# A change to a kernel

A Trainium2 kernel in Tile. Each change is traced through the code before it is run; then its result is given, and at the end why.

## The inputs

From the reference program:

~~~python
D_MODEL = 1024
BATCH = 1
SEQ = 512
DEPTH = 2
D_FF = 2816
EPS = 1e-6
FOURIER_GROUPS = 8
FOURIER_GROUP_DIM = 128
FOURIER_WIDTH = FOURIER_GROUPS * FOURIER_GROUP_DIM
DIL_PAIRS = ((128, 1), (512, 4), (2048, 16))
DIL_HEADS_PER_GROUP = 2
DIL_HEAD_DIM = 64
DIL_HEADS = DIL_HEADS_PER_GROUP * len(DIL_PAIRS)
DIL_WIDTH = DIL_HEADS * DIL_HEAD_DIM
DIL_OUT_WIDTH = DIL_HEADS_PER_GROUP * DIL_HEAD_DIM
DIFF_HEADS = 4
DIFF_HEAD_DIM = 64
DIFF_QK_WIDTH = DIFF_HEADS * 2 * DIFF_HEAD_DIM
DIFF_V_DIM = 2 * DIFF_HEAD_DIM
DIFF_V_WIDTH = DIFF_HEADS * DIFF_V_DIM
SUBLN_EPS = 1e-5
Q_BLOCK = 128
IN_WIDTH = FOURIER_WIDTH + 3 * DIL_WIDTH + 2 * DIFF_QK_WIDTH + DIFF_V_WIDTH
N_BRANCHES = 3
NUM_BUCKETS = 32
MAX_DISTANCE = 1024
N_BIAS_HEADS = DIL_HEADS + DIFF_HEADS
NEG_INF = -1e30
kernel_name = "hybrid_gated_fourier_dilated_diff_encoder"
_drawn_inputs = setup_inputs
def setup_inputs(seed: int = 0) -> dict:
    key = jax.random.key(seed)
    ks = jax.random.split(key, 26)
    def nrm(k, shape, fan_in):
        return jax.random.normal(k, shape, jnp.float32) * (fan_in ** -0.5)
    def gain(k, shape):
        return 1.0 + 0.05 * jax.random.normal(k, shape, jnp.float32)
    L = DEPTH
    return {
        "x": jax.random.normal(ks[0], (BATCH, SEQ, D_MODEL), jnp.float32),
        "g_ffn1": gain(ks[1], (L, D_MODEL)),
        "w_ffn1_gate": nrm(ks[2], (L, D_MODEL, D_FF), D_MODEL),
        "w_ffn1_up": nrm(ks[3], (L, D_MODEL, D_FF), D_MODEL),
        "w_ffn1_down": nrm(ks[4], (L, D_FF, D_MODEL), D_FF),
        "g_mix": gain(ks[5], (L, D_MODEL)),
        "w_in": nrm(ks[6], (L, D_MODEL, IN_WIDTH), D_MODEL),
        "w_gate": nrm(ks[7], (L, D_MODEL, N_BRANCHES * D_MODEL), D_MODEL),
        "b_gate": 0.02 * jax.random.normal(ks[8], (L, N_BRANCHES * D_MODEL), jnp.float32),
        "w_br_a": nrm(ks[9], (L, FOURIER_WIDTH, D_MODEL), FOURIER_WIDTH),
        "w_br_b": nrm(ks[10], (L, DIL_OUT_WIDTH, D_MODEL), DIL_OUT_WIDTH),
        "w_br_c": nrm(ks[11], (L, DIFF_V_WIDTH, D_MODEL), DIFF_V_WIDTH),
        "w_out": nrm(ks[12], (L, D_MODEL, D_MODEL), D_MODEL),
        "lam_q1": 0.1 * jax.random.normal(ks[13], (L, DIFF_HEAD_DIM), jnp.float32),
        "lam_k1": 0.1 * jax.random.normal(ks[14], (L, DIFF_HEAD_DIM), jnp.float32),
        "lam_q2": 0.1 * jax.random.normal(ks[15], (L, DIFF_HEAD_DIM), jnp.float32),
        "lam_k2": 0.1 * jax.random.normal(ks[16], (L, DIFF_HEAD_DIM), jnp.float32),
        "subln_g": gain(ks[17], (L, DIFF_V_DIM)),
        "rel_bias": 0.5 * jax.random.normal(ks[18], (NUM_BUCKETS, N_BIAS_HEADS), jnp.float32),
        "g_ffn2": gain(ks[19], (L, D_MODEL)),
        "w_ffn2_gate": nrm(ks[20], (L, D_MODEL, D_FF), D_MODEL),
        "w_ffn2_up": nrm(ks[21], (L, D_MODEL, D_FF), D_MODEL),
        "w_ffn2_down": nrm(ks[22], (L, D_FF, D_MODEL), D_FF),
        "g_final": gain(ks[23], (D_MODEL,)),
    }
def setup_inputs(seed=0):
    import zlib
    import numpy as np
    out = dict(_drawn_inputs(seed))
    spreads = {}
    factors = {'b_gate': 8.0, 'lam_q1': 3.32, 'lam_k1': 2.879, 'lam_q2': 3.246, 'lam_k2': 3.84}
    for name, (base, spread) in spreads.items():
        noise = np.random.default_rng([zlib.crc32(name.encode()), seed]).standard_normal(out[name].shape)
        drawn = base * np.exp(spread * noise) if base else spread * noise
        out[name] = __import__('jax').numpy.asarray(drawn.astype(out[name].dtype))
    for name, factor in factors.items():
        out[name] = (out[name] * factor).astype(out[name].dtype)
    return out
~~~

## The kernel

This version passes the check below. Parts that the changes do not touch are left out, as marked.

~~~python
import math
from collections import deque
from contextlib import ExitStack
import numpy as np
import concourse.bass as bass
import concourse.tile as tile
from concourse import mybir
from concourse._compat import with_exitstack
F32 = mybir.dt.float32
F32R = mybir.dt.float32r
AF = mybir.ActivationFunctionType
ALU = mybir.AluOpType
P = 128
S = 512
D = 1024
KD = D // P
DFF = 2816
NF = DFF // P
DEPTH = 2
NTB = S // P
EPS = 1e-6
SUBLN_EPS = 1e-5
NDIL = 2
NDIFF = 4
UNITS_IN_FLIGHT = 4
GATES_AHEAD = 4
HEAD_US = 6.0
BUCKETS = 32
MAXDIST = 1024
NEG = -1e30
FGROUPS = ((0, 8), (8, 16), (16, 22))
OH_DIFF, OH_D1, OH_D4, OH_D16, OH_N = 0, 1024, 2048, 2304, 2560
def _bucket(rel):
    half = BUCKETS // 2
    exact = half // 2
    n = np.abs(rel)
    nf = np.maximum(n, 1).astype(np.float32)
    large = exact + (
        np.log(nf / np.float32(exact)) / np.float32(math.log(MAXDIST / exact)) * np.float32(half - exact)
    ).astype(np.int32)
    large = np.minimum(large, half - 1)
    return np.where(rel > 0, half, 0) + np.where(n < exact, n, large)
def _onehot():
    oh = np.zeros((BUCKETS + 1, OH_N), np.float32)
    def put(col, rel, valid):
        if valid:
            oh[int(_bucket(np.array(rel))), col] = 1.0
        else:
            oh[BUCKETS, col] = 1.0
# ... lines 50 to 71 left out
class Estimate:
    def __init__(self):
        self.time = self.ready = 0.0
    def pe(self, us):
        self.time += us
        self.ready = self.time + 0.1
    def engine(self, raw, fixed, each):
        return _Engine(self, raw, fixed, each)
class _Engine:
    def __init__(self, est, raw, fixed, each):
        self.est, self.raw, self.fixed, self.each, self.free = est, raw, fixed, each, 0.0
    def __getattr__(self, name):
        call = getattr(self.raw, name)
        def issue(out, *args, **kwargs):
            n = 1
            for d in out.shape[1:]:
                n *= d
            self.free = max(self.free, self.est.ready) + self.fixed + n * self.each
            self.est.ready = self.free + 0.1
            return call(out, *args, **kwargs)
        return issue
@with_exitstack
def encoder_kernel(ctx: ExitStack, tc: tile.TileContext, I: dict, out: bass.AP):
    nc = tc.nc
    T = nc.tensor
    cpool = ctx.enter_context(tc.tile_pool(name="consts", bufs=1))
    xpool = ctx.enter_context(tc.tile_pool(name="x", bufs=1))
    pairs = ctx.enter_context(tc.tile_pool(name="pairs", bufs=21))
    xspool = ctx.enter_context(tc.tile_pool(name="xs", bufs=KD))
    wpool = ctx.enter_context(tc.tile_pool(name="w", bufs=3))
    tpool = ctx.enter_context(tc.tile_pool(name="t", bufs=6))
    npool = ctx.enter_context(tc.tile_pool(name="n", bufs=1))
    spool = ctx.enter_context(tc.tile_pool(name="s", bufs=4))
    psum = ctx.enter_context(tc.tile_pool(name="ps", bufs=8, space=bass.MemoryType.PSUM))
    dram = ctx.enter_context(tc.tile_pool(name="dr", bufs=1, space=bass.MemoryType.DRAM))
    est = Estimate()
    V, A = est.engine(nc.vector, 0.07, 1.04e-3), est.engine(nc.scalar, 0.2, 0.83e-3)
    G = est.engine(nc.gpsimd, 0.2, 2.4e-3)
    uid = [0]
    def nm(s):
        uid[0] += 1
        return f"{s}{uid[0]}"
    def pair(dtype=F32R, shape=(2, 512)):
        return pairs.tile([P, *shape], dtype, tag="pair", name=nm("pr"))
    def xpair():
        return xspool.tile([P, 2, 512], F32R, tag="xs", name=nm("xs"))
    def tmp():
        return tpool.tile([P, 512], F32, tag="t", name=nm("t"))
    def tma():
        return tpool.tile([P, 512], F32, tag="ta", name=nm("ta"), bufs=8)
    def acc():
        return psum.tile([P, 512], F32, tag="acc", name=nm("acc"))
    def small(n, tag):
        return spool.tile([P, n], F32, tag=tag, name=nm(tag))
    def f(ap):
        return ap.bitcast(F32)
    def split(hi, lo, src):
        A.activation(hi, src, AF.Copy)
        V.tensor_tensor(lo, src, f(hi), op=ALU.subtract)
    def beside(*args, **kwargs):
        t = est.ready
        A.activation(*args, **kwargs)
        est.ready = t
    def splits(parts, at):
        ready = []
        for (hi, lo, src), t in zip(parts, at):
            est.ready = t
            A.activation(hi, src, AF.Copy)
            ready.append(est.ready)
        for (hi, lo, src), t in zip(parts, ready):
            est.ready = t
            V.tensor_tensor(lo, src, f(hi), op=ALU.subtract)
    def mm(ps, w, xx, start, stop, us):
        T.matmul(ps, w, xx, start=start, stop=stop)
        est.pe(us)
    def mm3(ps, w, xx, start, stop, us=0.228):
        mm(ps, w[1], xx[0], start, False, us)
        mm(ps, w[0], xx[1], False, False, us)
        mm(ps, w[0], xx[0], False, stop, us)
    class Op:
        def __init__(self, src, nb, body, sums=False):
            self.src, self.nb, self.body, self.sums = src, nb, body, sums
            self.w, self.done, self.at = None, False, 0.0
        def parts(self, n):
            return [wpool.tile([P, 896], F32R, tag=t, name=nm(t), bufs=4)[:, :n] for t in ("whi", "wlo")]
        def raw(self):
            return wpool.tile([P, 1024], F32, tag="raw", name=nm("raw"), bufs=4)
# ... lines 159 to 195 left out
        def weights(self):
            if self.w is None:
                deque(self.load(), 0)
            return self.w
# ... lines 200 to 202 left out
    later = deque()
    def push(src, nb, body, sums=False):
        op = Op(src, nb, body, sums)
        ops.append(op)
        return op
    def spawn(gen, at=0.0):
        c = [at, gen]
        chains.append(c)
        return c
    def advance(c):
        est.ready = c[0]
        try:
            wait = next(c[1])
            c[0] = est.ready + wait
        except StopIteration:
            chains.remove(c)
# ... lines 219 to 235 left out
    def step():
        ready = [c for c in chains if c[0] <= est.time]
        if ready:
            advance(min(ready, key=lambda c: c[0]))
        elif not fill():
            est.time = min(c[0] for c in chains)
    def until(op):
        while not op.done:
            step()
    def drain():
        while ops or running[0]:
            step()
    def finish(c):
        while c in chains:
            advance(c)
    def run(gens, inflight, at=0.0):
        gens = deque(gens)
        active = []
        while gens or active:
            active = [c for c in active if c in chains]
            if gens and len(active) < inflight:
                active.append(spawn(gens.popleft(), max(at, est.time)))
            elif active:
                step()
    def wk(w, k, n=P):
        per = w[0][0].shape[1] // n
        i, k = divmod(k, per)
        return w[i][0][:, k * n:(k + 1) * n], w[i][1][:, k * n:(k + 1) * n]
    def hl(p):
        return p[:, 0], p[:, 1]
    def project(ps, w, xs, k0=0, first=True, last=True):
        for k in range(len(xs)):
            mm3(ps, wk(w, k0 + k), xs[k], first and k == 0, last and k == len(xs) - 1)
            yield
    def seven(te, to, share):
        sh, sl, a = pair(), pair(), pair()
# ... lines 272 to 276 left out
        sh, sl, a = (t.rearrange("p a (b c) -> p (a b) c", b=2) for t in (sh, sl, a))
# ... lines 278 to 291 left out
        return ((a[:, 0], a[:, 3]), (a[:, 1], b[:, 0]), (a[:, 2], b[:, 1]),
                *((sh[:, i], sl[:, i]) for i in range(4)))
    SEVEN = ((0, 0), (5, 5), (4, 3), (3, 4), (2, 6), (6, 2), (1, 1))
    def sevenfold(po, w, xs, first, last):
        for m, (ww, xx) in enumerate(zip(w, xs)):
            for i, (wi, xi) in enumerate(SEVEN):
                mm3(po[i // 2][:, i % 2 * 256:i % 2 * 256 + 256], (ww[0][:, wi], ww[1][:, wi]), xx[xi],
                    first and m == 0 and i % 2 == 0, last and m == len(xs) - 1 and (i % 2 == 1 or i == 6), 0.12)
                if i % 2:
                    yield
    vecs = cpool.tile([P, I["vecs"].shape[1]], F32, name="vecs")
    nc.sync.dma_start(vecs, I["vecs"])
    x = xpool.tile([P, KD, S], F32, name="x")
    ident = cpool.tile([P, P], F32, name="ident")
    ones = cpool.tile([P, 1], F32, name="ones")
    V.memset(ones, 1.0)
    ones_r = cpool.tile([P, P], F32R, name="ones_r")
    V.tensor_copy(ones_r, ones.to_broadcast([P, P]))
    mhalf = cpool.tile([P, 4], F32, name="mhalf")
    V.memset(mhalf, -0.5)
    halfb = cpool.tile([P, DEPTH * 24], F32, name="halfb")
    cosf = cpool.tile([P, P], F32, name="cosf")
    VEC_G, VEC_B, VEC_SUB = 0, (3 * DEPTH + 1) * KD, (3 * DEPTH + 1) * KD + DEPTH * 24
    def gain(i, k):
        return vecs[:, VEC_G + i * KD + k:VEC_G + i * KD + k + 1]
    def rstd_cols(sq, scale, eps, tag):
        ss = acc()
        for c in range(NTB):
            mm(ss[:, c:c + 1], sq[:, c * P:(c + 1) * P], ones, True, True, 0.21)
        return rstd(ss, NTB, scale, eps, tag)
    def rstd(ss, n, scale, eps, tag):
        v = small(4, tag + "v")
        V.tensor_scalar(v[:, :n], ss[:, :n], scale, eps, op0=ALU.mult, op1=ALU.add)
        r = small(4, tag + "r")
        G.tensor_tensor(r[:, :n], v[:, :n], mhalf[:, :n], op=ALU.pow)
        return r[:, :n]
    def diagonals(cols):
        n = cols.shape[1]
        ch = spool.tile([P, 4], F32R, tag="ch", name=nm("ch"))
        cl = small(4, "cl")
        split(ch[:, :n], cl[:, :n], cols)
        dg = pair()
        for i, c in enumerate((f(ch), cl)):
            V.tensor_tensor(dg[:, i, :n * P].rearrange("p (c q) -> p c q", c=n),
                            ident.unsqueeze(1).to_broadcast([P, n, P]),
                            c[:, :n].unsqueeze(2).to_broadcast([P, n, P]), op=ALU.mult)
        return dg
    def bcast(dg, n=NTB):
        ps = acc()
        mm(ps[:, :n * P], ones_r, dg[:, 1, :n * P], True, False, 0.054 * n)
        mm(ps[:, :n * P], ones_r, dg[:, 0, :n * P], False, True, 0.054 * n)
        return ps
    class Norm:
        def __init__(self, i):
            self.i, self.xs = i, [None] * KD
            self.n = 0
            self.chain = self.rows = None
            self.late = deque()
        def pairs(self, k):
            p = xpair()
            beside(p[:, 0], x[:, k, :], AF.Copy, scale=gain(self.i, k))
            V.scalar_tensor_tensor(p[:, 1], x[:, k, :], gain(self.i, k), f(p[:, 0]),
                                   op0=ALU.mult, op1=ALU.subtract)
            self.xs[k] = hl(p)
        def square(self, k):
            if self.n == 0:
                self.sum = npool.tile([P, 512], F32, tag="sum", name=nm("sum"))
                beside(self.sum, x[:, k, :], AF.Square)
            else:
                sq = tmp()
                beside(sq, x[:, k, :], AF.Square)
                V.tensor_add(self.sum, self.sum, sq)
            self.n += 1
            if self.n == KD:
                self.chain = spawn(self.stats(), min(est.ready, est.time + 6.0))
        def stats(self):
            self.cols = rstd_cols(self.sum, 1.0 / D, EPS, "nr")
            yield 2.0
            dg = diagonals(self.cols)
            yield 2.0
            ps = bcast(dg)
            self.rows = npool.tile([P, 512], F32, tag="rows", name=nm("rows"))
            A.activation(self.rows, ps, AF.Copy)
        def block(self, k):
            self.pairs(k)
            self.square(k)
        def ready(self):
            finish(self.chain)
        def flush(self):
            while self.late:
                self.late.popleft()()
        def then(self, act):
            def wait():
                while self.rows is None:
                    yield 0.2
                self.flush()
            if self.rows is not None and not self.late:
                act()
                return
            self.late.append(act)
            if len(self.late) == 1:
                spawn(wait(), est.time)
# ... lines 394 to 396 left out
    class LastNorm:
        def __init__(self):
            self.sum = [None, None]
        def block(self, k, half):
            cs = slice(half * 256, half * 256 + 256)
            sq = tmp()
            A.activation(sq[:, :256], x[:, k, cs], AF.Square)
            A.activation(x[:, k, cs], x[:, k, cs], AF.Copy, scale=gain(3 * DEPTH, k))
            if k == 0:
                self.sum[half] = npool.tile([P, 256], F32, tag="sum", name=nm("sum"))
                V.tensor_copy(self.sum[half], sq[:, :256])
            elif k < KD - 1:
                V.tensor_add(self.sum[half], self.sum[half], sq[:, :256])
            else:
                spawn(self.finish(half, (self.sum[half], sq)), est.ready)
        def finish(self, half, parts):
            ss = acc()
            for c in range(2):
                for i, sq in enumerate(parts):
                    mm(ss[:, c:c + 1], sq[:, c * P:(c + 1) * P], ones, i == 0, i == 1, 0.21)
            dg = diagonals(rstd(ss, 2, 1.0 / D, EPS, "nr"))
            yield 1.2
# ... lines 419 to 424 left out
    def ffn(l, which, norm, nxt):
        wg, wu, wd = (I[f"w_ffn{which}_{n}"][l] for n in ("gate", "up", "down"))
        wq = I[f"w_ffn{which}_quad"][l]
        hs = [None] * NF
        forms = [j < FGROUPS[-1][0] for j in range(NF)]
        share = []
        def tile_ops(j):
            pg = []
            def gate(w):
                pg.append(acc())
                yield from project(pg[0], w, norm.xs)
            def up(w):
                pu = acc()
                yield from project(pu, w, norm.xs)
                def act():
# ... lines 440 to 445 left out
                    V.tensor_mul(b, b, c)
                    if not forms[j]:
                        h = pair()
                        split(h[:, 0], h[:, 1], b)
                        hs[j] = hl(h)
                    else:
                        hs[j] = b
                        e = j - j % 2
                        if any(j in g[:1] for g in FGROUPS):
                            share.clear()
                        if hs[e] is not None and hs[e + 1] is not None:
                            hs[e] = seven(hs[e], hs[e + 1], share)
                norm.then(act)
            push(wg[j], KD, gate)
            push(wu[j], KD, up)
        def down_ops(o, f0, f1, half=None):
            po = []
            cs = slice(0, 512) if half is None else slice(half * 256, half * 256 + 256)
            us = 0.228 if half is None else 0.12
            def part(a0, a1):
                def body(w):
                    if a0 == f0:
                        po.append(acc())
                    for k in range(a0, a1):
                        mm3(po[0][:, cs], wk(w, k - a0), [t[:, cs] for t in hs[k]], k == f0, k == f1 - 1, us)
                        yield
                    if a1 == f1:
                        V.scalar_tensor_tensor(x[:, o, cs], po[0][:, cs], 0.5, x[:, o, cs],
                                               op0=ALU.mult, op1=ALU.add)
                        if half is not None:
                            nxt.block(o, half)
                        elif f1 == NF:
# ... lines 478 to 480 left out
        def quad_ops(o, f0, f1):
            po = []
            def part(a0, a1):
                def body(w):
                    if a0 == f0:
                        po.extend(acc() for _ in range(4))
                    yield from sevenfold(po, w, [hs[k] for k in range(a0, a1, 2)], a0 == f0, a1 == f1)
                    if a1 == f1:
                        later.append(lambda: combine(po, o))
                push(wq[o // 2][:, a0 * 256:a1 * 256], 2 * (a1 - a0), body, True)
            for a0 in range(f0, f1, 4):
                part(a0, min(a0 + 4, f1))
        def combine(po, o):
            p1, p6, p7, p5, p3, p4, p2 = (po[i // 2][:, i % 2 * 256:i % 2 * 256 + 256] for i in range(7))
            h1, vu, c2, c1 = tmp()[:, :256], tmp(), tmp(), tmp()
            v, u = vu[:, :256], vu[:, 256:]
            A.activation(h1, p1, AF.Copy, scale=0.5)
            V.scalar_tensor_tensor(v, p6, 0.5, h1, op0=ALU.mult, op1=ALU.subtract)
            V.scalar_tensor_tensor(u, p7, 0.5, v, op0=ALU.mult, op1=ALU.add)
            V.scalar_tensor_tensor(c2.rearrange("p (t c) -> p t c", t=2),
                                   p5.unsqueeze(1).to_broadcast([P, 2, 256]), 0.5,
                                   vu.rearrange("p (t c) -> p t c", t=2), op0=ALU.mult, op1=ALU.add)
            V.scalar_tensor_tensor(c2[:, :256], p3, 0.5, c2[:, :256], op0=ALU.mult, op1=ALU.add)
            V.tensor_add(x[:, o + 1, :], x[:, o + 1, :], c2)
            V.scalar_tensor_tensor(c1[:, 256:], p4, 0.5, u, op0=ALU.mult, op1=ALU.subtract)
            V.scalar_tensor_tensor(c1[:, :256], p2, 0.5, h1, op0=ALU.mult, op1=ALU.add)
            V.tensor_add(x[:, o, :], x[:, o, :], c1)
        downs = deque()
        for f0, f1 in FGROUPS:
# ... lines 510 to 513 left out
            if forms[f0]:
                downs.extend((o, f0, f1) for o in range(0, KD, 2))
        for half in (0, 1) if isinstance(nxt, LastNorm) else (None,):
            for o in range(KD):
                down_ops(o, f0, f1, half)
    skewed = []
    def bias_tables():
        rel = cpool.tile([BUCKETS + 1, 10], F32, name="rel")
        V.memset(rel[BUCKETS:BUCKETS + 1, :], NEG)
        nc.sync.dma_start(rel[:BUCKETS, :], I["rel_bias"])
        vecd = dram.tile([10, OH_N], F32, name="vecd")
        for c in range(OH_N // 512):
            oh = tma()
            nc.sync.dma_start(oh[:BUCKETS + 1, :], I["c_onehot"][:, c * 512:(c + 1) * 512])
            yield 6.0
            ps = acc()
            mm(ps[:10, :], rel, oh[:BUCKETS + 1, :], True, True, 0.86)
            tb = tma()
            V.tensor_copy(tb[:10, :], ps[:10, :])
            nc.sync.dma_start(vecd[:, c * 512:(c + 1) * 512], tb[:10, :])
        for head in range(10):
            c0, n, step_, pitch = (
                (OH_D1, 1023, 4, 1536), (OH_D4, 255, 1, 384), (OH_D16, 255, 1, 384)
            )[head // 2] if head < 6 else (OH_DIFF, 1023, 1, 1152)
            sk = dram.tile([P, pitch], F32, name=f"skew{head}")
            nc.sync.dma_start(
                bass.AP(tensor=sk.tensor, offset=sk.offset, ap=[[pitch + step_, P], [1, n]]),
                bass.AP(tensor=vecd.tensor, offset=vecd.offset + head * OH_N + c0, ap=[[0, P], [1, n]]))
            skewed.append(sk)
            yield 3.0
    def toeplitz(dst, head, base, n):
        nc.sync.dma_start(dst, skewed[head][:, base:base + n])
    def token_major(l, norm, name, n, evict):
        ps = []
        def body(kk):
            def go(w):
                if kk == 0:
                    ps.extend(acc() for _ in range(NTB))
                for tb in range(NTB):
                    for k2 in range(2):
                        k = 2 * kk + k2
                        xx = tuple(t[:, tb * P:(tb + 1) * P] for t in norm.xs[k])
                        ww = wk(w, k2, n)
                        mm3(ps[tb][:, :n], xx, ww, k == 0, k == KD - 1, 0.228 * n / 512)
                        yield
                if kk == KD // 2 - 1:
# ... lines 560 to 564 left out
        return op
    def feature_tile(l, norm, t, scale, use):
        def body(w):
            ps = acc()
            yield from project(ps, w, norm.xs)
            norm.ready()
            o = tmp()
            if scale is None:
                V.tensor_mul(o, ps, norm.rows)
            else:
                V.scalar_tensor_tensor(o, ps, scale, norm.rows, op0=ALU.mult, op1=ALU.mult)
            use(o)
        return push(I["w_in"][l][t], KD, body)
    HALF = (slice(0, 64), slice(64, 128))
    def stack_query(view, q2, src):
        for m in range(2):
            own, other = HALF[m], HALF[1 - m]
            A.activation(view(q2[own, m]), src[own], AF.Copy)
            V.tensor_tensor(view(q2[other, m]), src[own], view(f(q2[own, m])), op=ALU.subtract)
    kzs = deque()
    for i in range(2):
        kz = cpool.tile([P, 2, 512], F32R, name=f"kz{i}")
        for m in range(2):
            nc.gpsimd.memset(f(kz[HALF[1 - m], m]), 0.0)
        kzs.append(kz)
    def stack_key(src):
        kz = kzs[0]
        kzs.rotate(1)
        k2 = pair()
        for m in range(2):
            own, other = HALF[m], HALF[1 - m]
            A.activation(kz[own, m], src[own], AF.Copy)
            V.tensor_tensor(k2[own, m], src[own], f(kz[own, m]), op=ALU.subtract)
            A.activation(k2[other, m], src[own], AF.Copy)
        return kz, k2
    def stacked(ps, q2, cols, key, m):
        kz, k2 = key
        mm(ps, q2[:, m, cols], k2[:, m], True, False, 0.228)
        mm(ps, q2[:, m, cols], kz[:, m], False, True, 0.228)
    def by4(ap):
        return ap.rearrange("p (u r) -> p r u", r=4)
    def fourier_tables():
        chan = pair()
        raw = tma()
        nc.sync.dma_start(raw[:, :256], I["c_chan"])
        split(chan[:, 0, :256], chan[:, 1, :256], raw[:, :256])
        pos = []
        for i in range(2):
            raw = tma()
            nc.sync.dma_start(raw, I["c_pos"][i])
            t = pair()
            split(t[:, 0], t[:, 1], raw)
            pos.append(t)
        return chan, pos
    def fold(norm, eo):
        def evict(ps):
            for b in range(2):
                a0 = tma()
                A.activation(a0, ps[b], AF.Copy, scale=norm.cols[:, b:b + 1])
                for par in range(2):
                    t = tma()
                    V.scalar_tensor_tensor(t, ps[b + 2], norm.cols[:, b + 2:b + 3], a0, op0=ALU.mult,
                                           op1=(ALU.add, ALU.subtract)[par])
                    p = pair()
                    split(p[:, 0], p[:, 1], t)
                    eo[par].append(p)
        return evict
    def fourier_group(g, eo, chan, pos, ya):
        gs = slice(g % 4 * P, (g % 4 + 1) * P)
        z = acc()
        z4 = z.rearrange("p (h n) -> p h n", h=4)
        for par in range(2):
            for b in range(2):
                bs = slice(b * 256, (b + 1) * 256)
                e = eo[par][b]
                mm3(z4[:, par:4:2, :], (e[:, 0, gs], e[:, 1, gs]),
                    (pos[par][:, 0, bs], pos[par][:, 1, bs]), b == 0, b == 1, 0.108)
        zp = pair()
        split(zp[:, 0], zp[:, 1], z)
        zn = small(1, "zn")
        V.tensor_copy(zn, z[:, 256:257])
        yield 0.1
        pq = acc()
        for i in range(2):
            hs = slice(i * 256, (i + 1) * 256)
            cs = slice(i * P, (i + 1) * P)
            mm3(pq[:, hs], (chan[:, 0, cs], chan[:, 1, cs]), (zp[:, 0, hs], zp[:, 1, hs]), True, True, 0.108)
        mm(pq[:, 256:257], cosf, zn, True, True, 0.21)
        q = tma()
        A.activation(q[:, :256], pq[:, 256:], AF.Copy)
        y = tma()
        V.tensor_tensor(y[:, :256].rearrange("p (j r) -> p r j", r=2),
                        pq[:, :256].rearrange("p (r j) -> p r j", r=2),
                        q[:, :256].rearrange("p (r j) -> p r j", r=2), op=ALU.subtract)
        V.tensor_tensor(y[:, 510:256:-2], pq[:, 1:128], q[:, 1:128], op=ALU.add)
        V.tensor_tensor(y[:, 511:256:-2], pq[:, 128:256], q[:, 128:256], op=ALU.add)
        V.tensor_copy(y[:, 0:1], pq[:, 0:1])
        V.tensor_copy(y[:, 256:257], q[:, 0:1])
# ... lines 663 to 665 left out
    def dilated_inputs(l, norm):
        d = {}
        def values(ps):
            v0 = pair(F32, (NTB, P))
            vt = pair(F32, (NTB, 256))
            for tb in range(NTB):
                r = norm.cols[:, tb:tb + 1]
                A.activation(v0[:, tb, :], ps[tb][:, :P], AF.Copy, scale=r)
                A.activation(vt[:, tb, :], ps[tb][:, P:384], AF.Copy, scale=r)
            vd = dram.tile([S, 256], F32, name=nm("vd"))
            nc.sync.dma_start(vd.rearrange("(t p) c -> p t c", p=P), vt)
            v12 = pair(F32, (4, 2, 2, 64))
            nc.sync.dma_start(v12, vd.rearrange("(u r) (g s c) -> u r g s c", r=4, g=2, s=2))
            d["v0"], d["v12"] = v0, v12
        def query(g):
            def use(q):
                if g == 0:
                    q0 = d["q0"] = pair()
                    stack_query(lambda ap: ap.rearrange("p (r u) -> p r u", r=4), q0, by4(q))
                else:
                    if g == 1:
                        d["q12"] = pair(F32)
                    A.activation(d["q12"][:, g - 1].rearrange("p (r u) -> p r u", r=4), by4(q), AF.Copy)
            return use
        def key(g):
            def use(k):
                if g == 0:
                    d["k0"] = stack_key(k)
                else:
                    if g == 1:
                        d["k12"] = pair(F32)
                    A.activation(d["k12"][:, g - 1].rearrange("p (r u) -> p r u", r=4), by4(k), AF.Copy)
            return use
        def push_values():
            token_major(l, norm, "w_vb", 384, values)
        def push_qk():
            for g in range(3):
                feature_tile(l, norm, g, 0.125, query(g))
                op = feature_tile(l, norm, 3 + g, None, key(g))
            return op
        return d, push_values, push_qk
    def dilated_bias(s):
        b0 = pair(F32, (1024,))
        toeplitz(b0[:, :515], s, 508, 515)
        toeplitz(b0[:, 516:644], 2 + s, 127, P)
        toeplitz(b0[:, 644:772], 4 + s, 127, P)
        return b0
    def dilated_unit(d, po, s, r, bias):
        q0, k0, q12, k12, v0, v12 = (d[n] for n in ("q0", "k0", "q12", "k12", "v0", "v12"))
        sl = slice(s * 64, s * 64 + 64)
        rs = slice(r * P, (r + 1) * P)
        if s not in bias:
            bias[s] = dilated_bias(s)
        b0 = bias[s]
        la, lb = acc(), acc()
        stacked(la, q0, rs, k0, s)
        for g in range(2):
            mm(lb[:, g * P:(g + 1) * P], q12[sl, g, rs], k12[sl, g, rs], True, True, 0.216)
        ta, tb_ = tma(), tma()
        m1, m2 = small(1, "m1"), small(1, "m2")
        V.tensor_tensor_reduce(ta, la, b0[:, 3 - r:515 - r], -1.0, 3e38, ALU.add, ALU.min, m1)
        V.tensor_tensor_reduce(tb_[:, :256], lb[:, :256], b0[:, 516:772], -1.0, m1, ALU.add, ALU.min, m2)
        s2 = small(2, "s2")
        A.activation(ta, ta, AF.Exp, bias=m2, scale=-1.0, accum_out=s2[:, 0:1])
        A.activation(tb_[:, :256], tb_[:, :256], AF.Exp, bias=m2, scale=-1.0, accum_out=s2[:, 1:2])
        yield 0.1
        z = small(1, "z")
        V.tensor_add(z, s2[:, 0:1], s2[:, 1:2])
        V.reciprocal(z, z)
        V.tensor_scalar(ta, ta, z, None, op0=ALU.mult)
        V.tensor_scalar(tb_[:, :256], tb_[:, :256], z, None, op0=ALU.mult)
        yield 0.1
        qa, qb_ = acc(), acc()
        for c in range(4):
            T.transpose(qa[:, c * P:(c + 1) * P], ta[:, c * P:(c + 1) * P], ident)
            est.pe(0.109)
        for g in range(2):
            T.transpose(qb_[:, g * P:(g + 1) * P], tb_[:, g * P:(g + 1) * P], ident)
            est.pe(0.109)
        pa, pb = tma(), tma()
        A.activation(pa, qa, AF.Copy)
        V.tensor_copy(pb[:, :256], qb_[:, :256])
        yield 0.1
        for c in range(4):
            mm(po[sl, rs], v0[:, c, sl], pa[:, c * P:(c + 1) * P], c == 0, False, 0.108)
        for g in range(2):
            mm(po[sl, rs], v12[:, r, g, s, :], pb[:, g * P:(g + 1) * P], False, g == 1, 0.108)
    def diff_inputs(l, norm):
        lam_init = 0.8 - 0.6 * math.exp(-0.3 * l)
        d = {"vc": [], "y": [None] * NDIFF}
        lq = tma()
        nc.sync.dma_start(lq[:, :256], bass.AP(tensor=I["lam"].tensor, offset=I["lam"].offset + l * 256,
                                               ap=[[0, P], [1, 256]]))
        e2 = small(2, "e2")
        lt = tma()
        for i in range(2):
            V.tensor_tensor_reduce(lt[:, :64], lq[:, 128 * i:128 * i + 64], lq[:, 128 * i + 64:128 * i + 128],
                                   1.0, 0.0, ALU.mult, ALU.add, e2[:, i:i + 1])
        A.activation(e2, e2, AF.Exp)
        nlam = d["nlam"] = small(1, "nlam")
        V.scalar_tensor_tensor(nlam, e2[:, 1:2], -lam_init, e2[:, 0:1], op0=ALU.add, op1=ALU.subtract)
        gs = d["gs"] = small(1, "gs")
        V.tensor_scalar(gs, vecs[:, VEC_SUB + l:VEC_SUB + l + 1], 1.0 - lam_init, None, op0=ALU.mult)
        def values(ps):
            for tb in range(NTB):
                r = norm.cols[:, tb:tb + 1]
                t = pair()
                A.activation(t[:, 0], ps[tb], AF.Copy, scale=r)
                V.scalar_tensor_tensor(t[:, 1], ps[tb], r, f(t[:, 0]), op0=ALU.mult, op1=ALU.subtract)
                d["vc"].append(t)
        token_major(l, norm, "w_vc", 512, values)
        return d
    def diff_qk(l, norm, d, h):
        def keep(name):
            def use(t):
                if name == "q":
                    d["bias", h] = pair(F32, (1024,))
                    toeplitz(d["bias", h][:, :896], 6 + h, 127, 896)
                    d[name, h] = pair()
                    stack_query(lambda ap: ap, d[name, h], t)
                else:
                    d[name, h] = stack_key(t)
            return use
        feature_tile(l, norm, 6 + h, 0.125, keep("q"))
        return feature_tile(l, norm, 10 + h, None, keep("k"))
    def diff_unit(d, h, b, hd):
        while not d["qk", h].done:
            yield 0.2
        est.ready = max(est.ready, d["qk", h].at)
        yield 0.0
        if "po" not in hd:
            hd["po"] = acc()
        bias, po, qp, kp = d["bias", h], hd["po"], d["q", h], d["k", h]
        bb, b2 = b // 2, b % 2
        bs = slice(b * P, (b + 1) * P)
        es = []
        z = small(2, "z2")
        for m in range(2):
            lg = acc()
            stacked(lg, qp, bs, kp, m)
            e = tma()
            mx = small(1, "mx")
            V.tensor_tensor_reduce(e, lg, bias[:, 384 - b * P:896 - b * P], -1.0, 3e38, ALU.add, ALU.min, mx)
            A.activation(e, e, AF.Exp, bias=mx, scale=-1.0, accum_out=z[:, m:m + 1])
            es.append(e)
        yield 0.1
        V.reciprocal(z, z)
        V.tensor_mul(z[:, 1:2], z[:, 1:2], d["nlam"])
        V.tensor_scalar(es[0], es[0], z[:, 0:1], None, op0=ALU.mult)
        V.scalar_tensor_tensor(es[0], es[1], z[:, 1:2], es[0], op0=ALU.mult, op1=ALU.add)
        yield 0.1
        if b2 == 0:
            hd["a", bb] = pair(F32R, (NTB, 256)), pair(F32R, (NTB, 256))
        ah, al = hd["a", bb]
        tr = acc()
        for c in range(NTB):
            T.transpose(tr[:, c * P:(c + 1) * P], es[0][:, c * P:(c + 1) * P], ident)
            est.pe(0.216)
        dst = slice(b2 * P, (b2 + 1) * P)
        tr3 = tr.rearrange("p (c q) -> p c q", c=NTB)
        A.activation(ah[:, :, dst], tr3, AF.Copy)
        V.tensor_tensor(al[:, :, dst], tr3, f(ah[:, :, dst]), op=ALU.subtract)
        hd["done"] = hd.get("done", 0) + 1
# ... lines 829 to 833 left out
        for c in range(NTB):
            hs = slice(h * P, (h + 1) * P)
            mm3(po[:, bb * 256:(bb + 1) * 256], (d["vc"][c][:, 0, hs], d["vc"][c][:, 1, hs]),
                (ah[:, c, :], al[:, c, :]), c == 0, c == NTB - 1, 0.108)
        if bb == 1:
            d["ln", h] = spawn(diff_norm(d, h, po), est.ready)
    def diff_norm(d, h, po):
        sq = tma()
        A.activation(sq, po, AF.Square)
        yield 0.1
        cols = rstd_cols(sq, 1.0 / P, SUBLN_EPS, "sr")
# ... lines 845 to 847 left out
        rb = bcast(dg)
        rs = tma()
        A.activation(rs, rb, AF.Copy)
        o = tma()
        V.scalar_tensor_tensor(o, po, d["gs"], rs, op0=ALU.mult, op1=ALU.mult)
        y = pair()
        split(y[:, 0], y[:, 1], o)
        d["y"][h] = hl(y)
    def gate(l, norm, b, o, use):
        def body(w):
            ps = acc()
            yield from project(ps, w, norm.xs)
            norm.ready()
            t = tmp()
            V.tensor_mul(t, ps, norm.rows)
            c = l * 24 + b * KD + o
            A.activation(t, t, AF.Tanh, bias=halfb[:, c:c + 1], scale=0.5)
            use(t)
        return push(I["w_gate"][l][b * KD + o], KD, body)
    def branch(src, nb, ys, use):
        def body(w):
            ps = acc()
            yield from project(ps, w, ys())
            use(ps)
        return push(src, nb, body)
    def mix(l, norm, nxt):
        chan, pos = fourier_tables()
        eos = [([], []), ([], [])]
        ya = [None] * KD
        a0 = token_major(l, norm, "w_a0", 512, fold(norm, eos[0]))
        dd, push_values, push_qk = dilated_inputs(l, norm)
        push_values()
        until(a0)
        a1 = token_major(l, norm, "w_a1", 512, fold(norm, eos[1]))
        dqk = push_qk()
        def groups(half):
            run([fourier_group(4 * half + g, eos[half], chan, pos, ya) for g in range(4)], 2, est.ready)
        groups(0)
        until(a1)
        groups(1)
        until(dqk)
        m = [None] * KD
        ts = [{} for _ in range(3)]
        def gated(t, y, out):
            V.scalar_tensor_tensor(out, t, 1.0, y, op0=ALU.add, op1=ALU.mult)
        def hold(b, o):
            return lambda t: ts[b].__setitem__(o, t)
        def keep(o):
            def use(y):
                if o % 2 == 0:
                    p = pair(F32)
                    m[o], m[o + 1] = p[:, 0], p[:, 1]
                A.activation(m[o], y, AF.Copy)
            return use
        def add(o):
            def use(y):
                t = ts[1][o]
                gated(t, y, t)
                V.tensor_add(m[o], m[o], t)
            return use
        for o in range(KD):
            branch(I["w_br_a"][l][o], KD, lambda: ya, keep(o))
        c = diff_inputs(l, norm)
        c["qk", 0] = diff_qk(l, norm, c, 0)
        po = acc()
        bias = {}
        run([dilated_unit(dd, po, s, r, bias) for s in range(2) for r in range(4)], 2)
        yb = pair()
        A.activation(by4(yb[:, 0]), po.rearrange("p (r u) -> p r u", r=4), AF.Copy)
        V.tensor_tensor(by4(yb[:, 1]), po.rearrange("p (r u) -> p r u", r=4), by4(f(yb[:, 0])), op=ALU.subtract)
        until(c["qk", 0])
        o = 0
        for h in range(1, NDIFF + 1):
            if h < NDIFF:
                c["qk", h] = diff_qk(l, norm, c, h)
            for _ in range(2):
                gate(l, norm, 0, o, lambda t, o=o: gated(t, m[o], m[o]))
                gate(l, norm, 1, o, hold(1, o))
                branch(I["w_br_b"][l][o], 1, lambda: [hl(yb)], add(o))
                o += 1
        for o in range(GATES_AHEAD):
            gate(l, norm, 2, o, hold(2, o))
        hds = [{} for _ in range(NDIFF)]
        run([diff_unit(c, h, b, hds[h]) for h in range(NDIFF) for b in range(NTB)], UNITS_IN_FLIGHT)
        merged = [None] * KD
        def merge(o):
            def use(y):
                t = ts[2][o]
                gated(t, y, t)
                V.tensor_add(t, m[o], t)
                mp = pair()
                split(mp[:, 0], mp[:, 1], t)
                merged[o] = hl(mp)
            return use
        def heads():
            for h in range(NDIFF):
                finish(c["ln", h])
            return c["y"]
        for o in range(KD):
            if o + GATES_AHEAD < KD:
                gate(l, norm, 2, o + GATES_AHEAD, hold(2, o + GATES_AHEAD))
            branch(I["w_br_c"][l][o], 4, heads, merge(o))
        def out_op(o):
            def body(w):
                ps = acc()
                yield from project(ps, w, merged)
                V.scalar_tensor_tensor(x[:, o, :], ps, 0.5, x[:, o, :], op0=ALU.mult, op1=ALU.add)
                nxt.block(o)
            push(I["w_out"][l][o], KD, body)
        for o in range(KD):
            out_op(o)
    norm, nxt = Norm(0), Norm(1)
# ... lines 960 to 972 left out
    est.time = HEAD_US
    def squares():
        for k in range(KD):
            norm.square(k)
            yield 0.0
    spawn(squares(), est.time)
    nc.sync.dma_start(ident, I["c_ident"])
    nc.sync.dma_start(cosf, I["c_chan"][:, :P])
    V.tensor_scalar(halfb, vecs[:, VEC_B:VEC_B + DEPTH * 24], 0.5, None, op0=ALU.mult)
    tables = spawn(bias_tables(), 40.0)
    for l in range(DEPTH):
# ... lines 984 to 988 left out
        mix(l, norm, nxt)
        norm, nxt = nxt, Norm(3 * l + 3) if l + 1 < DEPTH else LastNorm()
        ffn(l, 2, norm, nxt)
        drain()
        norm, nxt = nxt, Norm(3 * l + 4) if l + 1 < DEPTH else None
    while chains:
        step()
def _tiles(w):
    L, K, N = w.shape
    return w.reshape(L, K // P, P, N // P, P).transpose(0, 3, 2, 1, 4).reshape(L, N // P, P, K)
def _quads(w):
    L, K, N = w.shape
    b = w.reshape(L, K // 256, 2, P, N // 256, 2, P).transpose(0, 4, 3, 1, 2, 5, 6)
    q = np.stack([b[..., 0, 1, :], b[..., 0, 0, :], b[..., 1, 0, :], b[..., 1, 1, :]], 4)
    return q.reshape(L, N // 256, P, 2 * K)
def _layout(i):
    L = DEPTH
# ... lines 1006 to 1022 left out
    for l in range(L):
        for n in ("g_ffn1", "g_mix", "g_ffn2"):
            cols.append(i[n][l].reshape(KD, P).T)
    cols.append(i["g_final"].reshape(KD, P).T)
    for l in range(L):
        cols.append(i["b_gate"][l].reshape(24, P).T)
    for l in range(L):
        cols.append(i["subln_g"][l].reshape(1, P).T)
    a["vecs"] = np.concatenate(cols, 1)
    a["lam"] = np.stack([i["lam_q1"], i["lam_k1"], i["lam_q2"], i["lam_k2"]], 1)
# ... lines 1033 to 1038 left out
def kernel(**inputs):
    import concourse.bacc as bacc
    from concourse.bass_utils import run_bass_kernel_spmd
    arrays = _layout({k: np.asarray(v) for k, v in inputs.items()})
    nc = bacc.Bacc("TRN2", target_bir_lowering=False, num_devices=1, dynamic_dma_scratch_size=1024)
    aps = {
        k: nc.dram_tensor(f"in_{k}", v.shape, mybir.dt.from_np(v.dtype), kind="ExternalInput").ap()
        for k, v in arrays.items()
    }
    out = nc.dram_tensor("out_0", (D, S), F32, kind="ExternalOutput").ap()
# ... lines 1049 to 1054 left out
~~~

## The check

Each version is built for the chip and then run in the instruction-level simulator with its race detector on. The run must end, and the outputs must be finite and agree with the reference within bounds. A version can fail by a data race, a semaphore race, a deadlock, NaN or inf, wrong values, a read of memory that it has not written, or a refusal by the build. The simulator fills memory that was never written with NaN and refuses most reads of bytes that still belong to an earlier tile. Tile gives a tile its slot at its first write; tiles of one tag take their slots in the order in which the code first writes them, while other ready work may be reordered; a deadlock over slots is found when the kernel is built.

## Change 1, to the kernel above

~~~diff
--- before.py
+++ after.py
@@ -710,46 +710,55 @@
         toeplitz(b0[:, 516:644], 2 + s, 127, P)
         toeplitz(b0[:, 644:772], 4 + s, 127, P)
         return b0
-    def dilated_unit(d, po, s, r, bias):
+    def dilated_unit(d, po, r, bias):
         q0, k0, q12, k12, v0, v12 = (d[n] for n in ("q0", "k0", "q12", "k12", "v0", "v12"))
-        sl = slice(s * 64, s * 64 + 64)
         rs = slice(r * P, (r + 1) * P)
-        if s not in bias:
-            bias[s] = dilated_bias(s)
-        b0 = bias[s]
-        la, lb = acc(), acc()
-        stacked(la, q0, rs, k0, s)
+        if not bias:
+            bias.extend(dilated_bias(s) for s in range(2))
+        la, lb = [acc(), acc()], [acc(), acc()]
+        for s in range(2):
+            stacked(la[s], q0, rs, k0, s)
         for g in range(2):
-            mm(lb[:, g * P:(g + 1) * P], q12[sl, g, rs], k12[sl, g, rs], True, True, 0.216)
-        ta, tb_ = tma(), tma()
-        m1, m2 = small(1, "m1"), small(1, "m2")
-        V.tensor_tensor_reduce(ta, la, b0[:, 3 - r:515 - r], -1.0, 3e38, ALU.add, ALU.min, m1)
-        V.tensor_tensor_reduce(tb_[:, :256], lb[:, :256], b0[:, 516:772], -1.0, m1, ALU.add, ALU.min, m2)
-        s2 = small(2, "s2")
-        A.activation(ta, ta, AF.Exp, bias=m2, scale=-1.0, accum_out=s2[:, 0:1])
-        A.activation(tb_[:, :256], tb_[:, :256], AF.Exp, bias=m2, scale=-1.0, accum_out=s2[:, 1:2])
+            for s in range(2):
+                mm(lb[s][:, g * P:(g + 1) * P], q12[HALF[s], g, rs], k12[HALF[s], g, rs], True, True, 0.216)
+        ta, tb = [tma(), tma()], tma()
+        z = small(2, "z")
+        for s in range(2):
+            bs = slice(s * 256, s * 256 + 256)
+            m1, m2 = small(1, "m1"), small(1, "m2")
+            V.tensor_tensor_reduce(ta[s], la[s], bias[s][:, 3 - r:515 - r], -1.0, 3e38, ALU.add, ALU.min, m1)
+            V.tensor_tensor_reduce(tb[:, bs], lb[s][:, :256], bias[s][:, 516:772], -1.0, m1, ALU.add, ALU.min, m2)
+            s2 = small(2, "s2")
+            A.activation(ta[s], ta[s], AF.Exp, bias=m2, scale=-1.0, accum_out=s2[:, 0:1])
+            A.activation(tb[:, bs], tb[:, bs], AF.Exp, bias=m2, scale=-1.0, accum_out=s2[:, 1:2])
+            V.tensor_add(z[:, s:s + 1], s2[:, 0:1], s2[:, 1:2])
         yield 0.1
-        z = small(1, "z")
-        V.tensor_add(z, s2[:, 0:1], s2[:, 1:2])
         V.reciprocal(z, z)
-        V.tensor_scalar(ta, ta, z, None, op0=ALU.mult)
-        V.tensor_scalar(tb_[:, :256], tb_[:, :256], z, None, op0=ALU.mult)
+        for s in range(2):
+            bs = slice(s * 256, s * 256 + 256)
+            V.tensor_scalar(ta[s], ta[s], z[:, s:s + 1], None, op0=ALU.mult)
+            V.tensor_scalar(tb[:, bs], tb[:, bs], z[:, s:s + 1], None, op0=ALU.mult)
         yield 0.1
-        qa, qb_ = acc(), acc()
-        for c in range(4):
-            T.transpose(qa[:, c * P:(c + 1) * P], ta[:, c * P:(c + 1) * P], ident)
-            est.pe(0.109)
-        for g in range(2):
-            T.transpose(qb_[:, g * P:(g + 1) * P], tb_[:, g * P:(g + 1) * P], ident)
-            est.pe(0.109)
-        pa, pb = tma(), tma()
-        A.activation(pa, qa, AF.Copy)
-        V.tensor_copy(pb[:, :256], qb_[:, :256])
+        pt = []
+        for i, t in enumerate((*ta, tb)):
+            q = acc()
+            for c in range(4):
+                T.transpose(q[:, c * P:(c + 1) * P], t[:, c * P:(c + 1) * P], ident)
+                est.pe(0.109)
+            p = tma()
+            if i == 2:
+                V.tensor_copy(p, q)
+            else:
+                A.activation(p, q, AF.Copy)
+            pt.append(p)
         yield 0.1
-        for c in range(4):
-            mm(po[sl, rs], v0[:, c, sl], pa[:, c * P:(c + 1) * P], c == 0, False, 0.108)
-        for g in range(2):
-            mm(po[sl, rs], v12[:, r, g, s, :], pb[:, g * P:(g + 1) * P], False, g == 1, 0.108)
+        for c in range(6):
+            for s in range(2):
+                if c < 4:
+                    v, p = v0[:, c, HALF[s]], pt[s][:, c * P:(c + 1) * P]
+                else:
+                    v, p = v12[:, r, c - 4, s, :], pt[2][:, s * 256 + (c - 4) * P:s * 256 + (c - 3) * P]
+                mm(po[HALF[s], rs], v, p, c == 0, c == 5, 0.108)
     def diff_inputs(l, norm):
         lam_init = 0.8 - 0.6 * math.exp(-0.3 * l)
         d = {"vc": [], "y": [None] * NDIFF}
@@ -910,8 +919,8 @@
         c = diff_inputs(l, norm)
         c["qk", 0] = diff_qk(l, norm, c, 0)
         po = acc()
-        bias = {}
-        run([dilated_unit(dd, po, s, r, bias) for s in range(2) for r in range(4)], 2)
+        bias = []
+        run([dilated_unit(dd, po, r, bias) for r in range(4)], 2)
         yb = pair()
         A.activation(by4(yb[:, 0]), po.rearrange("p (r u) -> p r u", r=4), AF.Copy)
         V.tensor_tensor(by4(yb[:, 1]), po.rearrange("p (r u) -> p r u", r=4), by4(f(yb[:, 0])), op=ALU.subtract)
~~~

### Trace

1. The hunks in order.
   - `dilated_unit` loses `s` and handles both heads for one `r`.
   - `bias` becomes a list that holds two `pair` tiles at once.
   - `la` and `lb` become two `acc` banks each, and the `lb` matmuls alternate `s`.
   - `ta` is two [128,512] tiles. `tb` is one tile, 256 columns per head. `z` becomes [128,2], with m1, m2 and s2 used once per head.
   - The normalisation multiplies per head by columns of `z`.
   - There are three transposes of four blocks, each with its own `q` and `p`.
   - The `po` matmuls alternate the two partition halves.
   - In `mix`, four units run, two in flight.

2. Names and shapes. `HALF` is (0:64, 64:128), assigned in the enclosing kernel body before any unit runs, and equals the old `sl`. `bias.extend(dilated_bias(s) for s in range(2))` completes before `bias[s]` is used, so both tables have their three toeplitz DMAs traced first. For r=0 the slice is 3:515, for r=3 it is 0:512; both lie inside the 515 written columns. 516:772 is filled by the two 128-column DMAs. These reads close.

3. Is every byte of `z`, `tb` and `p` written before its read? `V.tensor_add(z[:, s:s + 1], ...)` writes column 0 at s=0 and column 1 at s=1, before `V.reciprocal(z, z)`. The accumulator columns of `s2` come from the two Exp calls just above. `tb[:, 0:256]` and `tb[:, 256:512]` come from the two reduces, so the four transposes of `tb` find 512 written columns, and they fill all of `q` before `V.tensor_copy(p, q)`.

4. Index agreement. Head s, group g sits in `lb[s][:, g*128:]`, goes to `tb` column s*256+g*128, and its transpose keeps the block. In the last loop c=4 with s=0 reads 0:128, c=5 with s=0 reads 128:256, c=4 with s=1 reads 256:384, and c=5 with s=1 reads 384:512. The matching value is `v12[:, r, c - 4, s, :]`, group 0 then 1. For c<4, `pt[s]` pairs with `v0[:, c, HALF[s]]`. Each product has K=128, M=64, N=128. Values agree with the old mapping.

5. Do the alternating `lb` matmuls collide? s=0 contracts over partitions 0-63, s=1 over 64-127: two row tiles that may run together. The Trainium skill's PSUM page warns that different row tiles must not access one bank at the same time. Here s=0 always writes `lb[0]` and s=1 always `lb[1]`, and two live tiles of `acc` are different banks. Within `lb[0]`, g=1 with `start=True` clears bits over the bank, but g=0 was a finished one-matmul group, so its data stays. No conflict.

6. Do two open groups in `po` destroy one another? Order: s=0 c=0 start, s=1 c=0 start, s=0 c=1 add, s=1 c=1 add, up to c=5. Both are in one bank. The same page gives the zero region as the bank times the quadrants written. s=0 writes quadrants 0 and 1, s=1 writes 2 and 3, so the start of s=1 leaves the s=0 bits alone. These are column tiles, which may share a bank on disjoint partitions. The next r begins another group in those quadrants, but the last stage has no yield, so twelve matmuls of one unit are consecutive in the traced code, and TensorE matmuls start and complete in program order. Starting r=1 clears the bits of r=0 after its group is complete; only bits go, not data. Closed by `mm(po[HALF[s], rs], v, p, c == 0, c == 5, 0.108)`.

7. PSUM slots, eight banks. During the dilated units the queue may run `token_major(l, norm, "w_vc", 512, values)`, which holds four banks across yields. `po` is one once written. The new first stage wants four: 4+1+4 = 9. Does this deadlock? In first-write order the tiles are la0, la1, lb0, lb1. When lb1 finds no slot, la0 is already written by `stacked`, and its only reader is `V.tensor_tensor_reduce(ta[s], la[s], ...)` at s=0. That reduce needs la0, bias[0], a `ta` slot and an `m1` slot, none of which depends on lb1. It is ready work that may go ahead of the blocked matmul, and its end frees the slot of la0. So nine wanted banks cost a delay, not a cycle. The token-major banks need not be freed first.

8. The condition in step 7 needs `ta` slots: eight of them. Two units hold three each after their first stage: six. In the third stage of unit A, p0 follows the last read of ta[0], p1 that of ta[1], p2 that of `tb`. Live count then is at most 6, with one more in passing. If B transposes while A still holds its three p tiles, it is 3+3 with the same passing extra. `lq` and `lt` of `diff_inputs` have finished their uses before the run. Eight suffices.

9. Third-stage banks: each `q` is read by its copy before the next `q` is first written, so with four token-major banks and `po` there is room.

10. `pair` slots, 21. Both bias tables now live together; do they overflow? The heaviest point is before the last `w_br_a` branch ends: ya 8 (one per Fourier group; the assignment itself is among left-out lines), m 4, q0, k2 of k0, q12, k12, v0 and v12 6, bias 2: total 20. After it, ya frees 8 and vc 4, diff bias 1, diff q 1, diff k2 1 come in: 4+6+2+7 = 19, and with `yb` at most 20. chan, pos and eo tiles have had their last reader by the end of `groups(1)`. 20 of 21 fits. The queue picker `fill` is left out; this count assumes queue order for the ops.

11. Small tags, four slots each. m1, m2 and s2 are two per unit, each read for the last time within the first stage. The `z` tile lives through the second stage, two units at most. The `z` tile grows by 4 bytes per partition, so no space sum is needed. Tile orders slot reuse and in-place writes itself, and no explicit semaphore was added or removed.

12. Operand legality. Each reduce has one PSUM tensor input (`la` or `lb`) and one in SBUF; m1 is a [128,1] pointer in SBUF. The copies from `q` are on VectorE and ScalarE, not GpSimd. Transposes are fp32 into fp32 banks. SBUF inputs of `tensor_add` both start at partition 0.

13. Consumer. `run` leaves only after four units; r=0..3 times both halves fills all 512 columns of `po` on 128 partitions before `yb` is formed.

14. Weighing. The riskiest new accesses are the two open groups in one `po` bank, closed by disjoint quadrants through `HALF[s]`, and the four logits banks beside token-major, closed by the independent reduce of `la[0]`. The residual doubt is slot pressure in `pair` with left-out lines. The forecast is a pass.

Verdict before the run: it passes the check (chance of passing: 83 in 100).

### Result

The version passed the check. It also gave the right result on a Trainium2 chip.

## Why change 1 passed

A near version failed with a data race:

~~~text
PsumBankConflict: PSUM bank conflict (core 0): PE WRITE(acc866_4558) and the earlier PE WRITE(acc866_4558) both use PSUM bank 7, partitions 0-31, and nothing orders them: the earlier instruction is PE instruction #2478 and engine PE is only synchronized with PE instructions through #2411. PSUM collision: two Tensor Engine matmuls from different row tiles (stationary operands at SBUF partitions 0 and 64, tiling mode 64x128) write the same PSUM bank quadrant (partitions 0-127 and 0-127) without ordering. The PE array runs different row tiles of one tiling mode concurrently; on trn2 this is NRT error 1004 (PSUM_COLLISION) at 4 or more fp32 columns per matmul and silently wrong sums at 1-2 colum [cut]
~~~

From that version to this one:

~~~diff
--- before.py
+++ after.py
@@ -716,11 +716,10 @@
         if not bias:
             bias.extend(dilated_bias(s) for s in range(2))
-        la, lb = [acc(), acc()], acc()
+        la, lb = [acc(), acc()], [acc(), acc()]
         for s in range(2):
             stacked(la[s], q0, rs, k0, s)
         for g in range(2):
             for s in range(2):
-                mm(lb[:, s * 256 + g * P:s * 256 + (g + 1) * P], q12[HALF[s], g, rs], k12[HALF[s], g, rs],
-                   True, True, 0.216)
+                mm(lb[s][:, g * P:(g + 1) * P], q12[HALF[s], g, rs], k12[HALF[s], g, rs], True, True, 0.216)
         ta, tb = [tma(), tma()], tma()
         z = small(2, "z")
@@ -729,5 +728,5 @@
             m1, m2 = small(1, "m1"), small(1, "m2")
             V.tensor_tensor_reduce(ta[s], la[s], bias[s][:, 3 - r:515 - r], -1.0, 3e38, ALU.add, ALU.min, m1)
-            V.tensor_tensor_reduce(tb[:, bs], lb[:, bs], bias[s][:, 516:772], -1.0, m1, ALU.add, ALU.min, m2)
+            V.tensor_tensor_reduce(tb[:, bs], lb[s][:, :256], bias[s][:, 516:772], -1.0, m1, ALU.add, ALU.min, m2)
             s2 = small(2, "s2")
             A.activation(ta[s], ta[s], AF.Exp, bias=m2, scale=-1.0, accum_out=s2[:, 0:1])
~~~

The easiest place to break was the head-alternating matmul `q12[HALF[s], g, rs], k12[HALF[s], g, rs]`. Its operands start at SBUF partition 0 for s=0 and 64 for s=1, so consecutive matmuls use different 64-row tiles of the array. The line `mm(lb[s][:, g * P:(g + 1) * P], ...)` with `[acc(), acc()]` keeps them in different PSUM banks.

The near version wrote both heads into one `acc()`, at columns `s * 256 + g * P`. The columns were disjoint but the bank was shared. The message reports two PE writes to one tile, `acc866_4558`, in bank 7, with stationary operands at partitions 0 and 64 and tiling mode 64x128. The message does not name the source line of #2478 and its partner. Its 64x128 mode and partitions 0 and 64 fit the `q12` score matmuls of the two heads, and the lines that differ, which put those matmuls in separate banks, removed the conflict.

The deciding rule stands in the message and in the Trainium skill's PSUM page: different row tiles must not write one bank and quadrant at the same time. Program order on the engine does not help, because row tiles run concurrently.

The earlier kernel was safe because each unit handled one `s`, so each `lb` saw one row tile. The alternating writes to `po` differ: they contract over 128 partitions and separate by output partitions, hence column tiles on disjoint quadrants.

The trace in hindsight. Step 5 decided it: two row tiles, but "s=0 always writes `lb[0]` and s=1 always `lb[1]`", in different live banks. That is the line the near version lacked. The order in step 9 is only that of the code: the next transposes need not wait for the copy, and three `q` with four token-major banks and `po` still make 8 of 8. Recounted: 4+1+4 = 9 wanted banks against 8; 8+4+6+2 = 20 and at most 4+6+2+7+1 = 20 `pair` slots against 21; 6×2 = 12 `po` matmuls. The build settles the slot doubts of steps 7, 8 and 10: no deadlock. Step 10 partly rests on left-out lines (`fill`, the `ya` assignment) and assumes queue order. The chip run gave the right result too.

To carry over. When a change interleaves matmuls of one tiling mode whose stationary operands start at different SBUF partitions with fewer than 128 rows, check that different row tiles do not write the same PSUM bank and quadrant without ordering, for instance by giving each row tile its own PSUM tile; disjoint columns of one bank are not enough.
